# A change to a kernel

A Trainium2 kernel in raw Bass. Each change is traced through the code before it is run; then its result is given, and at the end why.

## The inputs

From the reference program:

~~~python
D_MODEL = 1024
BATCH = 1
SEQ = 512
DEPTH = 2
DEC_BATCH = 1
DEC_SEQ = 64
PAST_LEN = 128
CHUNK = 64
LEFT_CHUNKS = 8
BAND_PAST = LEFT_CHUNKS * CHUNK
BAND = BAND_PAST + CHUNK
N_HEADS = 16
HEAD_DIM = D_MODEL // N_HEADS
REL_CLIP = 128
N_REL = 2 * REL_CLIP + 1
CONV_WIDTH = 31
CONV_STATE = CONV_WIDTH - 1
N_GROUPS = 4
EXPERTS_PER_GROUP = 8
N_EXPERTS = N_GROUPS * EXPERTS_PER_GROUP
TOP_K_IN_GROUP = 2
D_EXPERT = D_MODEL // 4
N_MIXERS = 2
N_ATTN_LAYERS = (DEPTH + 1) // 2
N_CONV_LAYERS = DEPTH // 2
RMS_EPS = 1e-6
LN_EPS = 1e-5
KV_KEEP = min(BAND_PAST, PAST_LEN)
kernel_name = 'streaming_chunkattn_conformerconv_hmoe'
_drawn_inputs = setup_inputs
def setup_inputs(seed: int = 0) -> dict:
    key = jax.random.key(seed)
    ks = jax.random.split(key, 26)
    f32 = jnp.float32
    D = D_MODEL
    A, C, L = N_ATTN_LAYERS, N_CONV_LAYERS, DEPTH
    def nrm(k, shape, scale):
        return jax.random.normal(k, shape, f32) * scale
    return {
        'x_prompt': nrm(ks[0], (BATCH, SEQ, D), 1.0),
        'x_sample': nrm(ks[1], (DEC_BATCH, DEC_SEQ, D), 1.0),
        'cache_attn_k': nrm(ks[2], (A, DEC_BATCH, KV_KEEP, N_HEADS, HEAD_DIM), 1.0),
        'cache_attn_v': nrm(ks[3], (A, DEC_BATCH, KV_KEEP, N_HEADS, HEAD_DIM), 1.0),
        'cache_conv': nrm(ks[4], (C, DEC_BATCH, CONV_STATE, D), 0.5),
        'norm_mix': 1.0 + nrm(ks[5], (L, D), 0.05),
        'norm_ffn': 1.0 + nrm(ks[6], (L, D), 0.05),
        'norm_final': 1.0 + nrm(ks[7], (D,), 0.05),
        'w_qkv': nrm(ks[8], (A, D, 3 * D), D ** -0.5),
        'w_o': nrm(ks[9], (A, D, D), D ** -0.5),
        'rel_table': nrm(ks[10], (A, N_HEADS, N_REL), 0.5),
        'w_pw1': nrm(ks[11], (C, D, 2 * D), D ** -0.5),
        'b_pw1': nrm(ks[12], (C, 2 * D), 0.02),
        'w_dw': nrm(ks[13], (C, CONV_WIDTH, D), CONV_WIDTH ** -0.5),
        'b_dw': nrm(ks[14], (C, D), 0.02),
        'ln_g': 1.0 + nrm(ks[15], (C, D), 0.05),
        'ln_b': nrm(ks[16], (C, D), 0.02),
        'w_pw2': nrm(ks[17], (C, D, D), D ** -0.5),
        'b_pw2': nrm(ks[18], (C, D), 0.02),
        'w_group': nrm(ks[19], (L, D, N_GROUPS), D ** -0.5),
        'b_group': nrm(ks[20], (L, N_GROUPS), 0.01),
        'w_router': nrm(ks[21], (L, D, N_EXPERTS), D ** -0.5),
        'b_router': nrm(ks[22], (L, N_EXPERTS), 0.01),
        'w_gate': nrm(ks[23], (L, N_EXPERTS, D, D_EXPERT), D ** -0.5),
        'w_up': nrm(ks[24], (L, N_EXPERTS, D, D_EXPERT), D ** -0.5),
        'w_down': nrm(ks[25], (L, N_EXPERTS, D_EXPERT, D), D_EXPERT ** -0.5),
    }
def setup_inputs(seed=0):
    import zlib
    import numpy as np
    out = dict(_drawn_inputs(seed))
    spreads = {}
    factors = {'ln_b': 2.939}
    for name, (base, spread) in spreads.items():
        noise = np.random.default_rng([zlib.crc32(name.encode()), seed]).standard_normal(out[name].shape)
        drawn = base * np.exp(spread * noise) if base else spread * noise
        out[name] = __import__('jax').numpy.asarray(drawn.astype(out[name].dtype))
    for name, factor in factors.items():
        out[name] = (out[name] * factor).astype(out[name].dtype)
    return out
~~~

## The kernel

This version passes the check below. Parts that the changes do not touch are left out, as marked.

~~~python
from contextlib import ExitStack
import concourse.bass as bass
from concourse import mybir
F32 = mybir.dt.float32
I32 = mybir.dt.int32
ALU = mybir.AluOpType
ACT = mybir.ActivationFunctionType
AX = mybir.AxisListType
P = 128
ROWS64 = 64
BIG = 3.0e38
class Steps:
    def __init__(self, engine, sem):
        self.engine, self.sem, self.base, self.count = engine, sem, 0, 0
    def done(self, instruction):
        instruction.then_inc(self.sem, 1)
        self.count += 1
        self.engine.wait_ge(self.sem, self.base + self.count)
    def behind(self, instruction):
        instruction.then_inc(self.sem, 1)
        self.count += 1
        self.engine.wait_ge(self.sem, self.base + self.count - 1)
# ... lines 23 to 28 left out
def encoder(nc, x_prompt, x_sample, cache_attn_k, cache_attn_v, cache_conv,
            norm_mix, norm_ffn, norm_final, w_qkv, w_o, rel_rev,
# ... lines 31 to 33 left out
    SEQ, D = x_prompt.shape[1:]
    DEC = x_sample.shape[1]
    TOKENS = SEQ + DEC
    TILES = SEQ // P + 1
    rows = [P] * (TILES - 1) + [DEC]
    C = D // P
# ... lines 40 to 43 left out
    TAPS = w_dw.shape[1]
    STATE = TAPS - 1
    GROUPS = w_group.shape[2]
    EXPERTS = w_router.shape[2]
# ... lines 48 to 57 left out
    RC = GROUPS + EXPERTS
    assert HD == CHUNK == DEC and HEADS * HD == D and KEEP == P and C == 8 and FC == 2
    SCALE = float(HD) ** -0.5
    KCOLS = SEQ + KEEP + DEC
    WIN = 2 * P
    EXT = P - 1 + WIN
    SPAN = STATE + SEQ + STATE + DEC
    OUTS = SPAN - STATE
    COPIES = P // HEADS
    STEPS = TILES
    with ExitStack() as ctx:
        def sb(name, shape, dt=F32):
            return ctx.enter_context(nc.sbuf_tensor(name, shape, dt))
        def sem(name):
            return ctx.enter_context(nc.semaphore(name))
        psum = ctx.enter_context(nc.psum_tensor("bank", [P, 8, 512], F32))
        bank = [psum[:, i, :] for i in range(8)]
# ... lines 75 to 82 left out
        xt_flat = arena[:, TILES * D:2 * TILES * D]
        ring = sb("ring", [P, 2, 2 * 3 * C * FE])
        work = sb("work", [P, 5952])
        gain = sb("gain", [P, 2, D])
        ident = sb("ident", [P, P])
        ones = sb("ones", [P, P])
        lower = sb("lower", [P, P])
# ... lines 90 to 95 stand in the diff
        warm = sb("warm", [P, 1])
        ln_eps = sb("ln_eps", [P, 1])
        cand = sb("cand", [P, EXPERTS])
        pen = sb("pen", [P, GROUPS])
        held = sb("held", [P, 2, EXPERTS])
        hot = sb("hot", [P, 2, TILES, EXPERTS])
        picked = sb("picked", [P, TILES, EXPERTS])
        before = sb("before", [P, TILES, EXPERTS])
# ... lines 104 to 142 left out
        gate_w = sb("gate_w", [P, 2, TILES])
        soft = sb("soft", [P, 3, 3, 2])
        rank_hot = qcmp_flat[:, 0:2 * CAP].rearrange("p (k r) -> p k r", k=2)
        expert_tok = qcmp_flat[:, 2 * CAP:2 * CAP + 2 * EXPERTS].rearrange("p (k e) -> p k e", k=2)
        xn = xn_flat[:].rearrange("p (j d) -> p j d", j=TILES)
# ... lines 148 to 154 stand in the diff
        y_at = [[ring[:, 1, (TILES * k + j) * D:(TILES * k + j + 1) * D] for j in range(TILES)] for k in range(2)]
        GU_SLOTS = 3
        EARLY_PAIRS = EPAIRS - 2
        FAR_FIRST = 2 * ((4 * C * FE - TILES * D + D - 1) // D)
        def cut(flat, sizes):
            out, at = [], 0
            for n in sizes:
                out.append(flat[:, at:at + n])
                at += n
            assert at <= flat.shape[1], (at, flat.shape)
            return out
        W3 = 3 * C * P
        part = cut(ring[:, 0, :], [W3, W3] + [TOKENS + DEC, KCOLS, (TILES + 1) * P] * 2 + [2 * SEQ])
# ... lines 168 to 192 left out
        ysb = [part[7], gain[:, 1, :]]
# ... lines 194 to 216 left out
        raw = gain[:, 1, :]
        DIAGS = P * (LAST_PE - 8)
        diag_flat = sb("diag", [P, DIAGS])
        tails = [a[:, C * TOKENS:C * TOKENS + 4 * P] for a in (xn_flat, xt_flat)] + [diag_flat[:]]
        diag = [tails[k // 4][:, k % 4 * P:(k % 4 + 1) * P] for k in range(LAST_PE)]
        sq = xt_flat[:, 0:C * TOKENS].rearrange("p (c t) -> p c t", c=C)
        x_in = [sem(f"x_in{j}") for j in range(TILES)]; small_in = sem("small_in"); gain_in = sem("gain_in"); consts = sem("consts")
        rel_in = sem("rel_in"); rel_ext = sem("rel_ext"); bias_in = sem("bias_in")
        bias_masked = sem("bias_masked"); zeros_in = sem("zeros_in"); wo_in = sem("wo_in")
        rooted = sem("rooted"); normed = sem("normed")
        turned = sem("turned"); turn_ev_a = sem("turn_ev_a"); turn_ev_d = sem("turn_ev_d")
        dve_steps = sem("dve_steps"); act_steps = sem("act_steps"); pool_steps = sem("pool_steps")
        wv_in = sem("wv_in"); wa_in = [sem(f"wa_in{s}") for s in range(2)]; vc_in = [sem(f"vc_in{s}") for s in range(2)]
        q_mm = sem("q_mm"); k_mm = sem("k_mm"); small_mm = sem("small_mm"); v_mm = sem("v_mm"); v4_mm = sem("v4_mm")
        q_ev = sem("q_ev"); k_ev = sem("k_ev"); small_ev = sem("small_ev"); v_ev = sem("v_ev"); v4_ev = sem("v4_ev")
        score_mm = sem("score_mm"); score_free = sem("score_free"); maxed = sem("maxed"); exped = sem("exped")
# ... lines 233 to 239 stand in the diff
        tabbed = sem("tabbed"); tabled = sem("tabled"); x_out = sem("x_out"); gathered = [sem(f"gathered{j}") for j in range(TILES)]
        combined = sem("combined")
        class ExpertSems:
            def __init__(self, tag, slots=2):
                two = lambda n: [sem(f"{tag}_{n}{s}") for s in range(slots)]
                self.y_free = sem(f"{tag}_y_free") if slots == 1 else None
                self.x_in, self.dn_in, self.y_out = two("x_in"), two("dn_in"), two("y_out")
                self.gu_in = [sem(f"{tag}_gu_in{s}") for s in range(slots if slots == 1 else GU_SLOTS)]
                (self.xt_mm, self.xt_ev_a, self.xt_ev_d, self.gu_mm, self.silu, self.hid, self.ht_mm, self.ht_ev,
                 self.dn_mm, self.y_ev_a, self.y_ev_d) = (
                    sem(f"{tag}_{n}") for n in ("xt_mm", "xt_ev_a", "xt_ev_d", "gu_mm", "silu", "hid", "ht_mm", "ht_ev",
                                                "dn_mm", "y_ev_a", "y_ev_d"))
        base = ExpertSems("ex")
        extras = [ExpertSems(f"ov{l}", 1) for l in range(LAYERS)]
        extra_end = sem("extra_end")
        raw_in = sem("raw_in"); raw_mm = sem("raw_mm"); raw_ev = sem("raw_ev")
        wp_in = [sem(f"wp_in{s}") for s in range(2)]; w2_in = sem("w2_in")
        glu_mm = sem("glu_mm"); sig_done = sem("sig_done"); glu_done = sem("glu_done");
# ... lines 258 to 265 stand in the diff
            r = rows[j]
            wait_x(act, n, j)
            out = junk[0:r, :] if n % 2 else xn[0:r, j, :]
            steps.done(nc.scalar.activation(out, x[0:r, j, :], ACT.Square, accum_out=ss[0:r, 0, j:j + 1]))
            nc.scalar.activation(ss[0:r, 1, j:j + 1], ss[0:r, 0, j:j + 1], ACT.Sqrt, bias=eps[0:r, :],
                                 scale=1.0 / D).then_inc(rooted, 1)
        def norm_dve(dve, steps, n, j):
            r = rows[j]
            dve.wait_ge(rooted, TILES * n + j + 1)
            steps.done(nc.vector.reciprocal(ss[0:r, 2, j:j + 1], ss[0:r, 1, j:j + 1]))
            if j == 0:
                dve.wait_ge(gain_in, 16 * (n + 1))
            wait_x(dve, n, j)
            out = (xf if n % 2 else xn)[0:r, j, :]
            nc.vector.scalar_tensor_tensor(out, x[0:r, j, :], ss[0:r, 2, j:j + 1], gain[0:r, 0, :], ALU.mult,
                                           ALU.mult).then_inc(normed, 1)
# ... lines 282 to 292 stand in the diff
                                         ident[0:r, 0:r])
            mm.then_inc(turned, 1)
        def turn_copy(eng, copy, n, j, half, done):
            r, at = rows[j], TILES * n + j
            if n == 1 and j == 0:
                for s in range(2):
                    eng.wait_ge(kv_out[s], 64 * PAIRS // 2 + 16)
            eng.wait_ge(turned, at + 1)
            src = bank[TURN_BANKS[at % 2][half]][:].rearrange("p (c t) -> p c t", c=4)
            dst = xw if n % 2 else xt
            copy(dst[:, 4 * half:4 * half + 4, j * P:j * P + r], src[:, :, 0:r]).then_inc(done, 1)
        def turn_act(act, n, j):
            turn_copy(act, nc.scalar.copy, n, j, 0, turn_ev_a)
        def turn_dve(dve, n, j):
            turn_copy(dve, nc.vector.tensor_copy, n, j, 1, turn_ev_d)
        def norms_act(act, steps, n):
# ... lines 309 to 318 stand in the diff
                    combine_dve(dve, steps, n // 2 - 1, j)
                if 1 <= j <= TILES:
                    norm_dve(dve, steps, n, j - 1)
                if j >= 2 and n < 2 * LAYERS:
                    turn_dve(dve, n, j - 2)
        def wait_x(eng, n, j):
            if n == 0:
                eng.wait_ge(x_in[j], 16)
            elif n % 2:
                eng.wait_ge(proj_ev, 2 * TILES * (n // 2) + 2 * (j + 1))
# ... lines 329 to 332 left out
        def xt_tile(c, j):
            return xt[:, c, j * P:j * P + rows[j]]
        def project_pe(pe, l, act_t, w, ready):
            LAST = TILES - 1
            def half(j, h, between):
                at = 2 * TILES * l + 2 * j + h
                if 2 * j + h >= 2:
                    pe.wait_ge(proj_ev, at - 1)
                if l == j == 0:
                    nc.tensor.matmul(bank[h][:], act_t[:, C - 1, 0:P], w[:, C - 1, h * HALF:(h + 1) * HALF],
                                     start=False, stop=True).then_inc(proj_mm, 1)
                    return
                for c in range(C):
# ... lines 346 to 349 left out
                    mm = nc.tensor.matmul(bank[3 + h][0:rows[j], :], act_t[:, c, j * P:j * P + rows[j]],
                                          w[:, c, h * HALF:(h + 1) * HALF], start=c == 0, stop=c == C - 1)
                mm.then_inc(proj_mm, 1)
            def both_halves():
                pe.wait_ge(proj_ev, 2 * TILES * l + 2 * LAST - 1)
                for c in range(C):
# ... lines 356 to 361 left out
                    for h in range(2):
                        mm = nc.tensor.matmul(bank[3][h * DEC:(h + 1) * DEC, :], act_t[:, c, SEQ:TOKENS],
                                              w[:, c, h * HALF:(h + 1) * HALF], start=c == 0, stop=c == C - 1)
                        if c == C - 1:
                            mm.then_inc(proj_mm, 1)
# ... lines 367 to 378 left out
            turn_pe(pe, 2 * l + 1, LAST)
            logits_pe(pe, l, LAST)
            ranks_pe(pe, l, LAST - 1)
            table_pe(pe, l, LAST - 1)
            ranks_pe(pe, l, LAST)
# ... lines 384 to 389 stand in the diff
                src = bank[3][h * DEC:(h + 1) * DEC, :] if j == LAST else bank[h if l == j == 0 else 3 + h][0:r, :]
# ... lines 391 to 397 stand in the diff
                    r = rows[j]
                    steps.done(nc.vector.tensor_tensor(x[0:r, j, :], x[0:r, j, :], bias_row[0:r, :], ALU.add))
                add(j, 0)
# ... lines 401 to 409 stand in the diff
                    turn_dve(dve, 2 * l + 1, j - 1)
                    if j >= 3:
                        table_dve(dve, steps, l, j - 3)
                    for part in range(3):
                        choose_dve(dve, steps, l, j - 1, part)
                add(j, 1)
                norm_dve(dve, steps, 2 * l + 1, j)
# ... lines 417 to 426 left out
        def step(t):
            i = t - 1
            if i < 0:
                return None, DEC, KEEP + DEC, SEQ, SEQ
# ... lines 431 to 434 left out
        def attn_pe(pe):
            def project(n, s, k, piece):
# ... lines 437 to 468 left out
                if piece == "v4":
                    pe.wait_ge(k_ev, 2 * n + 2)
                    for c in range(C // 2):
                        for e in range(2):
                            mm = nc.tensor.matmul(bank[1][e * DEC:(e + 1) * DEC, 0:P], xt_tile(2 * c + e, TILES - 1),
# ... lines 474 to 504 left out
            def values(n, s, k, t):
# ... lines 506 to 508 left out
                if t == 0:
# ... lines 510 to 512 left out
                    for j, m in ((TILES, KEEP), (TILES - 1, DEC)):
                        for h in range(2):
                            hd = slice(h * HD, (h + 1) * HD)
                            at = 0 if j == TILES else DEC
                            mm = nc.tensor.matmul(bank[2][hd, 0:DEC], vv[s][0:m, j, hd], pt[0:m, h, at:at + DEC],
# ... lines 518 to 529 left out
            def key_rows(n, s):
                pe.wait_ge(os_ev, n + 1)
                nc.tensor.transpose(bank[2][:, 0:P], kt[s][:, SEQ - KEEP:SEQ], ident[:, :])
                nc.tensor.transpose(bank[2][0:DEC, P:2 * P], kt[s][:, SEQ:TOKENS], ident[:, :]).then_inc(krow_mm, 1)
# ... lines 534 to 576 left out
            def first_value(j):
                pe.wait_ge(turn_ev_a, j + 1)
                pe.wait_ge(turn_ev_d, j + 1)
                if j == 0:
                    pe.wait_ge(wv_in, 16)
                    pe.sem_inc(wa_in[0], 16)
                last = j == TILES - 1
# ... lines 584 to 611 left out
        def attn_act(act, steps):
            def query_copy(n, s, h):
                act.wait_ge(q_mm, 2 * n + h + 1)
                nc.scalar.activation(qt[s][:, h * HT:(h + 1) * HT], bank[h][:, 0:HT], ACT.Copy, scale=SCALE).then_inc(q_ev, 1)
            def small_copy(n, s):
                act.wait_ge(small_mm, n + 1)
                nc.scalar.copy(kt[s][:, TOKENS:KCOLS], bank[2][:, P:2 * P]).then_inc(small_ev, 1)
            def key_row_copy(n, s, k):
# ... lines 620 to 622 left out
                nc.scalar.copy(k_rows[0:DEC, s, 1, :], bank[2][0:DEC, P:2 * P]).then_inc(krow_ev, 1)
# ... lines 624 to 631 left out
            def pt_copy(n, t):
                i, q, nk, q0, k0 = step(t)
                act.wait_ge(pt_mm, n * STEPS + t + PT_LEAD + 1)
                if i is None:
                    nc.scalar.copy(pt[:, :, 0:DEC], psum[:, 5:7, 0:DEC])
                    nc.scalar.copy(pt[0:DEC, :, DEC:2 * DEC], psum[0:DEC, 5:7, DEC:2 * DEC]).then_inc(pt_ev, 1)
                else:
                    nc.scalar.copy(pt[:, :, 0:nk], psum[:, 5:7, 0:nk]).then_inc(pt_ev, 1)
# ... lines 640 to 655 left out
            act.sem_inc(pt_ev, PT_LEAD)
            act.sem_inc(pt_mm, PT_LEAD)
            act.sem_inc(last_done, FREE)
            for m in (base, *extras):
                act.sem_inc(m.xt_ev_a, FREE)
                act.sem_inc(m.y_ev_a, FREE)
# ... lines 662 to 670 left out
        def attn_dve(dve, steps):
# ... lines 672 to 679 left out
            def value4_copy(n, s, k, b=1):
                dve.wait_ge(v4_mm, 2 * (n + 1))
                dve.wait_ge(kv_out[s], 64 * k + 16)
                rows4 = vv[s][0:DEC, TILES - 1, :]
                steps.done(V.tensor_copy(rows4, bank[b][DEC:2 * DEC, 0:P]))
                V.tensor_tensor(rows4, rows4, bank[b][0:DEC, 0:P], ALU.add).then_inc(v4_ev, 1)
            def add_bias(n, t):
# ... lines 687 to 692 left out
                here = lambda at, size: bias_pairs[0:q, dyn(n, 1), :, at:at + size].rearrange("p a h m -> p (a h) m")
                if i is None:
                    V.tensor_tensor(prob[0:q, b, :, KEEP:nk], psum[0:q, 3:5, 0:DEC], here(KEEP, DEC), ALU.add)
                    V.tensor_tensor(prob[0:q, b, :, 0:KEEP], psum[0:q, 3:5, DEC:nk], here(0, KEEP),
                                    ALU.add).then_inc(score_free, 1)
                else:
                    near = min(nk, WIN)
                    far = nk - near
                    if far:
                        V.tensor_tensor(prob[0:q, b, :, 0:far], psum[0:q, 3:5, 0:far],
                                        here(0, 1).to_broadcast([q, 2, far]), ALU.add)
# ... lines 704 to 707 left out
            def normalise(n, t):
# ... lines 709 to 711 left out
                steps.done(V.reciprocal(soft[0:q, b, 2, :], soft[0:q, b, 1, :]))
                for h in range(2):
                    ins = V.tensor_scalar(prob[0:q, b, h, 0:nk], prob[0:q, b, h, 0:nk], soft[0:q, b, 2, h:h + 1], None,
                                          ALU.mult)
                ins.then_inc(probs, 1)
            def sample_copy(n):
                dve.wait_ge(os_mm, n + 1)
                V.tensor_copy(xn_flat[:, dyn(n * TOKENS + SEQ, DEC)], bank[2][:, 0:DEC]).then_inc(os_ev, 1)
# ... lines 720 to 738 left out
            dve.sem_inc(score_free, SC_LEAD)
            for begins_free in (op_ev, *(x for m in (base, *extras) for x in (m.xt_ev_d, m.y_ev_d, m.hid))):
                dve.sem_inc(begins_free, FREE)
# ... lines 742 to 758 left out
        def attn_sync(sp):
# ... lines 760 to 770 left out
            sp.dma_start(bias_rows.rearrange("(i c) h m -> (c h) i m", c=COPIES),
                         rel_sb[:, 0:EXT].unsqueeze(1).to_broadcast([P, P // COPIES, EXT])).then_inc(bias_in, 16)
# ... lines 773 to 787 left out
        def attn_pool(pool):
            def store(n, s):
# ... lines 790 to 792 left out
                for src, dst in ((k_rows[:, s, 0, :], kp_out[0, 0]), (vv[s][:, TILES - 2, :], vp_out[0, 0])):
                    pool.dma_start(heads2d(dst)[:, cols(n)], src).then_inc(kv_out[s], 16)
                for src, dst in ((k_rows[0:DEC, s, 1, :], ks_out[0, 0]), (vv[s][0:DEC, TILES - 1, :], vs_out[0, 0])):
                    pool.dma_start(heads2d(dst)[KEEP - DEC:KEEP, cols(n)], src).then_inc(kv_out[s], 16)
            pool.wait_ge(bias_in, 32)
            pool.memset(bias[0:CHUNK, :, WIN - CHUNK:WIN], -BIG).then_inc(bias_masked, 1)
            zeros = lambda a: gain[:, 1, :].unsqueeze(1).to_broadcast([P, a, D])
# ... lines 800 to 802 left out
            rest_rows = slice(PAIRS * few, SLOTS // P)
            for s in range(2):
                pool.dma_start(y_rows[:, rest_rows, s * HALF:(s + 1) * HALF],
                               zeros(SLOTS // P - PAIRS * few)[:, :, 0:HALF]).then_inc(base.y_out[s], 16)
            with pool.Fori(0, PAIRS // 2) as it:
                for s in range(2):
                    store(2 * it + s, s)
                    pool.dma_start(y_rows[:, dyn((2 * it + s) * few, few), :], zeros(few)).then_inc(zeros_in, 16)
        def logits_at(j):
            return bank[4 if j >= TILES - 2 else 5][0:rows[j], 0:RC]
        def logits_pe(pe, l, j):
# ... lines 814 to 820 stand in the diff
                pe.wait_ge(proj_ev, 2 * TILES * l + 2 * (j + 1))
            elif TILES * l + j >= 1:
                pe.wait_ge(picks, TILES * l + j)
                if j >= 2:
                    pe.wait_ge(tabled, TILES * l + j - 1)
            for c in range(C):
                mm = nc.tensor.matmul(logits_at(j), xw[:, c, j * P:j * P + rows[j]], router_w[:, c, :],
                                      start=c == 0, stop=c == C - 1)
            mm.then_inc(route_mm, 1)
        def ranks_pe(pe, l, j):
            out = bank[6][:, j * EXPERTS:(j + 1) * EXPERTS]
            last = j == TILES - 1
# ... lines 833 to 838 left out
            if last:
                nc.tensor.matmul(bank[7][:, 0:EXPERTS], ones[:], before[:, j, :], start=True, stop=False)
                nc.tensor.matmul(bank[7][:, 0:EXPERTS], ones[:], picked[:, j, :], start=False, stop=True).then_inc(ranks, 1)
        def table_pe(pe, l, j):
            r, out = rows[j], bank[5][:, RC:RC + EPAIRS]
# ... lines 844 to 855 left out
        def choose_dve(dve, steps, l, j, part):
            V, do, r = nc.vector, steps.done, rows[j]
            t = lambda i: tok[0:r, i, j:j + 1]
            lg, le = logits[0:r, j, 0:GROUPS], logits[0:r, j, GROUPS:RC]
            kept, second_of, some = held[0:r, 0, :], held[0:r, 1, :], cand[0:r, :]
# ... lines 861 to 867 stand in the diff
                do(V.tensor_scalar(pen[0:r, :], few, t(1), -BIG, ALU.not_equal, ALU.mult))
                return
            grouped = lambda a: a.rearrange("p (g e) -> p g e", g=GROUPS)
            if part == 1:
                do(V.tensor_tensor(grouped(kept), grouped(le), pen[0:r, :].unsqueeze(2).to_broadcast([r, GROUPS, PER_GROUP]),
                                   ALU.add))
                do(V.tensor_reduce(t(2), kept, AX.X, ALU.max))
                do(V.scalar_tensor_tensor(some, kept, t(2), down_iota[0:r, :], ALU.is_equal, ALU.mult))
# ... lines 876 to 878 left out
            do(V.scalar_tensor_tensor(second_of, hot[0:r, 0, j, :], -BIG, kept, ALU.mult, ALU.add))
            do(V.tensor_reduce(t(4), second_of, AX.X, ALU.max))
            do(V.scalar_tensor_tensor(some, second_of, t(4), down_iota[0:r, :], ALU.is_equal, ALU.mult))
# ... lines 882 to 891 left out
        def slots_dve(dve, steps, l, j):
            V, do, r = nc.vector, steps.done, rows[j]
            do(V.tensor_scalar(expert_tok[0:r], hot[0:r, :, j, :], token_no[0:r, j:j + 1], None, ALU.mult))
            dve.wait_ge(ranked, TILES * l + j + 1)
            do(V.tensor_copy(rank_sb[:, j, :], bank[6][:, j * EXPERTS:(j + 1) * EXPERTS]))
            dve.sem_inc(placed, 1)
            do(V.tensor_tensor(at_slot[0:r, :, j, :], hot[0:r, :, j, :],
                               rank_sb[0:r, j, :].unsqueeze(1).to_broadcast([r, 2, EXPERTS]), ALU.mult))
            do(V.tensor_reduce(slot_f[0:r, :, j], at_slot[0:r, :, j, :], AX.X, ALU.add))
            V.tensor_tensor(rank_hot[0:r], r_iota[0:r, :].unsqueeze(1).to_broadcast([r, 2, CAP]),
                            slot_f[0:r, :, j].unsqueeze(2).to_broadcast([r, 2, CAP]), ALU.is_equal).then_inc(routed, 1)
        def table_dve(dve, steps, l, j):
            V, do, here = nc.vector, steps.done, bank[5][:, RC:RC + EPAIRS]
# ... lines 905 to 909 left out
            if j == TILES - 1:
                do(V.tensor_scalar(no_tok[:], held_tok[:], 0.0, float(2 * SLOTS), ALU.is_equal, ALU.mult))
                do(V.scalar_tensor_tensor(tok_at[:], held_tok[:], -1.0, no_tok[:], ALU.add, ALU.add))
                do(V.tensor_tensor(slot_at[:], slot_no[:], no_tok[:], ALU.add))
            dve.sem_inc(tabled, 1)
        def router_dve(dve, steps, l):
            V, do = nc.vector, steps.done
            def over_tiles(a):
                return a.unsqueeze(1).to_broadcast([P, TILES, EXPERTS])
# ... lines 919 to 921 left out
            do(V.tensor_tensor(qcmp, bank[7][:, 0:EXPERTS].unsqueeze(2).to_broadcast([P, EXPERTS, MAXQ]),
                               qrow[:].unsqueeze(1).to_broadcast([P, EXPERTS, MAXQ]), ALU.is_gt))
            do(V.tensor_reduce(more_tiles[:], qcmp, AX.X, ALU.add))
            do(V.tensor_tensor_scan(ends[:, 1:1 + EXPERTS], more_tiles[:], zero_e[:], 0.0, ALU.add, ALU.add))
            do(V.scalar_tensor_tensor(shift[:], ends[:, 0:EXPERTS], float(CAP), more_row[:], ALU.mult, ALU.add))
            do(V.tensor_tensor(place[:, 0, :, :], rank, over_tiles(first_row[:]), ALU.add))
            do(V.scalar_tensor_tensor(place[:, 1, :, :], rank, float(CAP), over_tiles(shift[:]), ALU.is_ge, ALU.mult))
            do(V.tensor_tensor(place[:, 0, :, :], place[:, 0, :, :], place[:, 1, :, :], ALU.add))
            do(V.tensor_tensor(at_slot[:], hot[:], place[:, 0, :, :].unsqueeze(1).to_broadcast([P, 2, TILES, EXPERTS]),
                               ALU.mult))
            do(V.tensor_reduce(slot_f[:], at_slot[:], AX.X, ALU.add))
            do(V.tensor_copy(slot[:], slot_f[:]))
            do(V.scalar_tensor_tensor(far_f[:], slot_f[:], float(EXPERTS * CAP), far_row[:, 0:2 * TILES].rearrange(
                "p (k j) -> p k j", k=2), ALU.is_lt, ALU.mult))
            do(V.tensor_tensor(far_f[:], far_f[:], slot_f[:], ALU.add))
            V.tensor_scalar(far_slot[:], far_f[:], float(-EXPERTS * CAP), None, ALU.add).then_inc(far_routed, 1)
            do(V.tensor_tensor(ocmp[:], orow[:].unsqueeze(2).to_broadcast([P, OVER, EXPERTS]),
                               ends[:, 1:1 + EXPERTS].unsqueeze(1).to_broadcast([P, OVER, EXPERTS]), ALU.is_ge))
# ... lines 940 to 946 left out
            dve.sem_inc(further_known, 1)
            far = far_row[:, 0:2 * TILES].rearrange("p (k j) -> p k j", k=2)
            for part, op in ((early_slot, ALU.is_ge), (late_slot, ALU.is_lt)):
                do(V.scalar_tensor_tensor(far_f[:], slot_f[:], float(EARLY_PAIRS * P), far, op, ALU.mult))
                do(V.tensor_tensor(part[:], far_f[:], slot_f[:], ALU.add))
            dve.sem_inc(further_known, 1)
            V.tensor_tensor(gexp[:], logits[:, :, 0:GROUPS], tok[:, 0, :].unsqueeze(2).to_broadcast([P, TILES, GROUPS]),
# ... lines 954 to 959 left out
            do(V.tensor_tensor(tok[:, 8, :], tok[:, 8, :], tok[:, 7, :], ALU.mult))
            do(V.reciprocal(gate_w[:, 0, :], tok[:, 8, :]))
            do(V.tensor_tensor(gate_w[:, 1, :], gate_w[:, 0, :], tok[:, 6, :], ALU.mult))
        def experts_pool(pool, l):
# ... lines 964 to 968 left out
                                        None, bounds_check=EXPERTS * CAP - 1,
                                        oob_is_err=False).then_inc(base.y_out[local % 2], 16)
            def far_rows(j, k):
                pool.indirect_dma_start(x_over, bass.IndirectOffsetOnAxis(far_slot[0:rows[j], k, j:j + 1], 0),
                                        xf[0:rows[j], j, :], None, bounds_check=OVER * CAP - 1, oob_is_err=False).then_inc(
# ... lines 974 to 979 stand in the diff
                rows_in(local)
            far = [(j, k) for j in range(TILES) for k in range(2)]
            pool.wait_ge(far_routed, l + 1)
            for n in range(FAR_FIRST):
                far_rows(*far[n])
# ... lines 985 to 1008 left out
        def y_rows_in(pool, j, k, part):
            pool.indirect_dma_start(y_at[k][j][0:rows[j], :], None, y_sorted,
                                    bass.IndirectOffsetOnAxis(part[0:rows[j], k, j:j + 1], 0),
# ... lines 1012 to 1020 left out
        def combine_dve(dve, steps, l, j):
            r = rows[j]
            dve.wait_ge(gathered[j], landed(j, l + 1))
            steps.done(nc.vector.scalar_tensor_tensor(x[0:r, j, :], y_at[0][j][0:r, :], gate_w[0:r, 0, j:j + 1],
                                                      x[0:r, j, :], ALU.mult, ALU.add))
            nc.vector.scalar_tensor_tensor(x[0:r, j, :], y_at[1][j][0:r, :], gate_w[0:r, 1, j:j + 1],
                                           x[0:r, j, :], ALU.mult, ALU.add).then_inc(combined, 1)
# ... lines 1028 to 1063 left out
        def ex_turn_copy(eng, copy, m, i, s, half, done):
            eng.wait_ge(m.xt_mm, i + 1)
            copy(xte[s][:, 4 * half:4 * half + 4, :], bank[half][:].rearrange("p (c r) -> p c r", c=4)).then_inc(done, 1)
# ... lines 1067 to 1070 left out
        def ex_hid_dve(dve, m, i, s):
            dve.wait_ge(m.silu, i + 1)
            nc.vector.tensor_tensor(hid, sg, bank[2 + s][:, FE:2 * FE], ALU.mult).then_inc(m.hid, 1)
# ... lines 1074 to 1076 left out
        def ex_y_copy(eng, copy, m, i, s, k, half, done):
# ... lines 1078 to 1082 left out
            copy(ysb[s][:, half * HALF:(half + 1) * HALF], bank[5 + half][:]).then_inc(done, 1)
# ... lines 1084 to 1114 left out
        def experts_act(act, l):
            ex_turn_copy(act, nc.scalar.copy, base, EPAIRS * l, 0, 0, base.xt_ev_a)
            router_act(act, l)
            def body(i, s, k, local, more):
                ex_silu_act(act, base, i, s)
                if more:
                    ex_turn_copy(act, nc.scalar.copy, base, i + 1, (s + 1) % 2, 0, base.xt_ev_a)
                ex_y_copy(act, nc.scalar.copy, base, i, s, k, 0, base.y_ev_a)
            turns(body, l)
            extra = extras[l]
            def further(i):
                ex_turn_copy(act, nc.scalar.copy, extra, i, 0, 0, extra.xt_ev_a)
                ex_silu_act(act, extra, i, 0)
                ex_y_copy(act, nc.scalar.copy, extra, i, 0, i, 0, extra.y_ev_a)
# ... lines 1129 to 1144 left out
        def gu_load(sp, l, p, which=(0, 1)):
            s = p % GU_SLOTS
            for w in which:
                src = (w_gate, w_up)[w]
                sp.dma_start(wgu[s][:, w, :, :, :].rearrange("p e c f -> p e (c f)"),
                             src[l, 2 * p:2 * p + 2].rearrange("e (p c) f -> p e (c f)", c=C)).then_inc(base.gu_in[s], 16)
# ... lines 1151 to 1153 left out
        def first_loads(sp, l, s):
# ... lines 1155 to 1159 left out
                dn_load(sp, l, s, s)
            if s == 1:
                def x_store(j):
                    sp.wait_ge(normed, TILES * (2 * l + 1) + j + 1)
                    sp.dma_start(x_rows[j * P:j * P + rows[j], :], xf[0:rows[j], j, :]).then_inc(x_out, 16)
# ... lines 1165 to 1173 stand in the diff
                dn_load(sp, l, s, s)
        def experts_sync(sp, l):
            if l == 1:
                sp.wait_ge(proj_ev, 2 * TILES * (l + 1))
                dn_load(sp, l, 1, 1)
            def loads(local):
                i = EPAIRS * l + local
                down_first = local >= GU_SLOTS
                if local + GU_SLOTS < EPAIRS and not down_first:
                    sp.wait_ge(base.gu_mm, i + 1)
                    gu_load(sp, l, local + GU_SLOTS)
# ... lines 1185 to 1187 left out
                if local + GU_SLOTS < EPAIRS and down_first:
                    gu_load(sp, l, local + GU_SLOTS)
            extra = extras[l]
            def extra_loads(o):
                sp.wait_ge(far_scattered, 16 * (2 * TILES - FAR_FIRST) * (l + 1))
                sp.dma_start(xe[0], rows_of(x_over, o)).then_inc(extra.x_in[0], 16)
                with sp.If(tiles - 2 * o < 2):
                    sp.sem_inc(extra.gu_in[0], 32)
                    sp.sem_inc(extra.dn_in[0], 16)
# ... lines 1197 to 1199 left out
            def expert_load(o, e):
                    expert = sp.value_load(over_expert[0:1, dyn(2 * o + e, 1)], min_val=0, max_val=EXPERTS - 1)
                    for w, src in enumerate((w_gate, w_up)):
                        sp.dma_start(wgu[GU_SLOTS - 1][:, w, e, :, :].rearrange("p c f -> p (c f)"),
                                     src[l, dyn(expert, 1)].rearrange("e (p c) f -> p (e c f)", c=C)).then_inc(extra.gu_in[0], 16)
                    sp.dma_start(wdn[0][:, e, :, :].rearrange("p c n -> p (c n)"),
                                 w_down[l, dyn(expert, 1)].rearrange("e (p c) n -> p (e c n)", c=FC)).then_inc(extra.dn_in[0], 16)
            def extra_store(o):
# ... lines 1208 to 1211 left out
                sp.sem_inc(extra.y_free, 1)
            sp.wait_ge(x_out, 16 * TILES * (l + 1))
            sp.wait_ge(far_first, 16 * FAR_FIRST * (l + 1))
            gu_load(sp, l, 2, (1,))
            sp.dma_start(gain[:, 0, :], broadcast(norm_mix[l + 1] if l + 1 < LAYERS else norm_final)).then_inc(gain_in, 16)
# ... lines 1217 to 1225 left out
            sp.sem_inc(extra.y_free, FREE)
# ... lines 1227 to 1234 left out
            sp.sem_inc(extra_end, 1)
# ... lines 1236 to 1268 left out
        def conv_pe(pe):
# ... lines 1270 to 1288 left out
            pe.wait_ge(turn_ev_d, TILES * 2 + HALF_TILES)
# ... lines 1290 to 1294 left out
            pe.wait_ge(turn_ev_d, TILES * 3)
# ... lines 1296 to 1332 left out
        def conv_act(act, steps):
            act.wait_ge(raw_mm, 1)
            nc.scalar.copy(chan, bank[5][:, 0:C * NV].rearrange("p (c v) -> p c v", c=C)).then_inc(raw_ev, 1)
            act.wait_ge(raw_mm, 2)
            nc.scalar.copy(state, bank[6][:, 0:C * STATE].rearrange("p (c k) -> p c k", c=C)).then_inc(raw_ev, 1)
# ... lines 1338 to 1349 left out
            def last(n, s):
                act.wait_ge(glu_done, 2 * n + 2 + GLU_LEAD)
                nc.scalar.copy(last_flat[:, dyn(2 * n * STATE, STATE)], u[s][:, SEQ:SEQ + STATE])
                nc.scalar.copy(last_flat[:, dyn((2 * n + 1) * STATE, STATE)], u[s][:, SPAN - STATE:SPAN]).then_inc(last_done, 1)
            def products(n, s, some):
                for m in some:
# ... lines 1356 to 1360 left out
                    nc.scalar.activation(out, u[s][:, m:m + OUTS], ACT.Copy, scale=cvec[s][:, m:m + 1]).then_inc(prod_done, 1)
            act.sem_inc(side_done, SIDE_LEAD)
# ... lines 1363 to 1389 left out
            nc.scalar.activation(sig[:, SEQ:TOKENS], bank[7][:, 0:DEC], ACT.Sqrt, bias=ln_eps[:]).then_inc(std_done, 1)
            for c in range(C):
                act.wait_ge(scaled, c + 1)
                nc.scalar.activation(dw[:, c, :], dw[:, c, :], ACT.Silu, bias=chan[:, c, TAPS + 2:TAPS + 3],
                                     scale=chan[:, c, TAPS + 1:TAPS + 2]).then_inc(swished, 1)
# ... lines 1395 to 1399 left out
        def conv_pool(pool):
            def chunk(n, s, more):
# ... lines 1402 to 1410 left out
                for at, end, m in ((0, SEQ, SEQ), (SEQ, OUTS, DEC)):
                    out = xn_flat[:, dyn(n * TOKENS + at, m)]
# ... lines 1413 to 1421 left out
        def conv_dve(dve, steps):
            V = nc.vector
            dve.sem_inc(conv_done, CONV_LEAD)
            dve.sem_inc(glu_done, GLU_LEAD)
            dve.sem_inc(prod_done, PROD_LEAD)
            for s in range(2):
                steps.done(V.memset(u[s][:, 0:STATE], 0.0))
            def gated(n, s, h, banks=NEXT_GLU):
# ... lines 1430 to 1434 left out
                if h == 0:
                    V.scalar_tensor_tensor(u[s][:, STATE:STATE + GT], bank[banks[0][0]][:, 0:GT], a, sig[:, 0:GT],
                                           ALU.add, ALU.mult).then_inc(glu_done, 1)
                    return
                V.scalar_tensor_tensor(u[s][:, STATE + GT:STATE + SEQ], bank[banks[1][0]][:, 0:SEQ - GT], a, sig[:, GT:SEQ], ALU.add,
                                       ALU.mult)
                V.scalar_tensor_tensor(u[s][:, SPAN - DEC:SPAN], bank[banks[1][0]][:, SEQ - GT:GT], a, sig[:, SEQ:TOKENS],
                                       ALU.add, ALU.mult).then_inc(glu_done, 1)
                dve.wait_ge(glu_done, 2 * n + 2 + GLU_LEAD)
            def taps(n, s, more):
                first = SIDE if more else LAST_DVE
                w = lambda t: cvec[s][:, t:t + 1]
                src = lambda t: u[s][:, t:t + OUTS]
                dve.wait_ge(conv_done, n + CONV_LEAD)
                steps.done(V.tensor_scalar(acc[0], src(first), w(first), cvec[s][:, TAPS:TAPS + 1], ALU.mult, ALU.add))
                steps.behind(V.tensor_scalar(acc[1], src(first + 1), w(first + 1), None, ALU.mult))
                for t in range(first + 2, TAPS - 1):
                    a = acc[(t - first) % 2]
                    steps.behind(V.scalar_tensor_tensor(a, src(t), w(t), a, ALU.mult, ALU.add))
# ... lines 1454 to 1457 left out
                outs = [(xn_flat[:, dyn(n * TOKENS + at, m)], slice(end - m, end), m)
                        for at, end, m in ((0, SEQ, SEQ), (SEQ, OUTS, DEC))]
                for out, cut_, m in outs:
                    ins = V.scalar_tensor_tensor(out, u[s][:, t + cut_.start:t + cut_.stop], w(t), a[:, cut_], ALU.mult, ALU.add)
# ... lines 1462 to 1478 left out
            for k in range(LAST_PE):
                t = LAST_SIDE + k
                ins = V.tensor_scalar(diag[k], ident[:], chan[:, C - 1, t:t + 1], None, ALU.mult)
# ... lines 1482 to 1493 left out
            for c in range(C):
                V.tensor_tensor(dw[:, c, 0:SEQ], dw[:, c, 0:SEQ], bank[0][:], ALU.subtract)
                V.tensor_tensor(dw[:, c, SEQ:TOKENS], dw[:, c, SEQ:TOKENS], bank[1][:, 0:DEC], ALU.subtract).then_inc(centred, 1)
            dve.wait_ge(std_done, 1)
            steps.done(V.reciprocal(sig[:], sig[:]))
            for c in range(C):
                V.tensor_tensor(dw[:, c, :], dw[:, c, :], sig[:], ALU.mult).then_inc(scaled, 1)
# ... lines 1501 to 1505 left out
        def _(sp):
            sp.dma_start(rel_sb[:, P - 1:P - 1 + WIN],
                         rel_rev[0, :, 0:WIN].unsqueeze(0).to_broadcast([COPIES, HEADS, WIN])).then_inc(rel_in, 16)
            for j in range(TILES):
                src = x_prompt[0, j * P:(j + 1) * P, :] if j < TILES - 1 else x_sample[0]
                sp.dma_start(x[0:rows[j], j, :], src).then_inc(x_in[j], 16)
                if j == 0:
                    sp.dma_start(gain[:, 0, :], broadcast(norm_mix[0])).then_inc(gain_in, 16)
            attn_sync(sp)
            for l in range(LAYERS):
                if l == 1:
                    conv_first(sp)
                sp.wait_ge(normed, TILES * (2 * l + 1))
# ... lines 1519 to 1524 stand in the diff
                    conv_sync(sp)
                    sp.wait_ge(conv_done, C + CONV_LEAD)
                    sp.dma_start(b2, broadcast(b_pw2[0])).then_inc(b2_in, 16)
                    sp.wait_ge(last_ev, 1)
                    sp.dma_start(cp_out[0, 0], last_rows[0:STATE, :]).then_inc(out_done, 16)
                    sp.dma_start(cs_out[0, 0], last_rows[STATE:2 * STATE, :]).then_inc(out_done, 16)
                    sp.wait_ge(out_done, 32)
# ... lines 1532 to 1535 left out
            for j in range(TILES):
                sp.wait_ge(normed, TILES * 2 * LAYERS + j + 1)
                dst = y_prompt[0, j * P:(j + 1) * P, :] if j < TILES - 1 else y_sample[0]
                sp.dma_start(dst, xn[0:rows[j], j, :]).then_inc(out_done, 16)
            sp.wait_ge(out_done, 16 * (TILES + 2))
        @block.gpsimd
        def _(pool):
# ... lines 1543 to 1545 left out
            pool.sem_inc(consts, 1)
            for t, fill, cmp, pat, mult, b in ((ident, 1.0, ALU.not_equal, [[-1, P]], 1, 0),):
                steps.done(pool.memset(t[:], 0.0))
                pool.affine_select(out=t[:], in_=t[:], compare_op=cmp, fill=fill, base=b, pattern=pat,
                                   channel_multiplier=mult).then_inc(consts, 1)
            pool.wait_ge(rel_in, 16)
            pool.tensor_copy(rel_sb[:, 0:P - 1], rel_sb[:, P - 1:P].to_broadcast([P, P - 1])).then_inc(rel_ext, 1)
# ... lines 1553 to 1556 left out
            steps.done(pool.memset(gain[:, 1, :], 0.0))
            for s in range(2):
                steps.done(pool.memset(qt[s][:, TOKENS:TOKENS + DEC], 0.0))
            steps.done(pool.memset(logits[:], 0.0))
# ... lines 1561 to 1568 left out
            steps.done(pool.tensor_scalar(first_row[:], up_i[:, 0:EXPERTS], float(CAP), None, ALU.mult))
            steps.done(pool.tensor_scalar(more_row[:], down_iota[:], -1.0, float(CAP), ALU.add, ALU.mult))
            steps.done(pool.tensor_scalar(qrow[:], orow[:, 1:1 + MAXQ], float(CAP), None, ALU.mult))
# ... lines 1572 to 1575 left out
            pool.sem_inc(consts, CONSTS - 2)
            pool.dma_start(heads2d(ks_out[0, 0])[0:KEEP - DEC, :], heads2d(cache_attn_k[0, 0])[DEC:KEEP, :]).then_inc(kv_out[0], 16)
            pool.dma_start(heads2d(vs_out[0, 0])[0:KEEP - DEC, :], heads2d(cache_attn_v[0, 0])[DEC:KEEP, :]).then_inc(kv_out[1], 16)
# ... lines 1579 to 1624 left out
_INS = ['x_prompt', 'x_sample', 'cache_attn_k', 'cache_attn_v', 'cache_conv', 'norm_mix', 'norm_ffn', 'norm_final',
# ... lines 1626 to 1650 left out
~~~

## The check

Each version is built for the chip and then run in the instruction-level simulator with its race detector on. The run must end, and the outputs must be finite and agree with the reference within bounds. A version can fail by a data race, a semaphore race, a deadlock, NaN or inf, wrong values, a read of memory that it has not written, or a refusal by the build. The simulator fills memory that was never written with NaN and refuses most reads of bytes that still belong to an earlier tile. The race detector takes semaphore waits and drains, with what follows from them, as order. Queue order serves between TensorE's matmuls and transposes, except in the row-tile case below; on another engine it does not order a compute instruction's write after an earlier compute instruction's read, whatever the distance. It also counts as data races, when nothing orders them, two engines on one PSUM bank and 32-partition quadrant, reads included; two matmuls from different row tiles of one tiling mode into one bank and quadrant; and two Pool instructions in which different Q7 cores both read or both write the same 16 partitions, the cores being counted from each operand's start partition. A wait on an engine's compute instruction covers its earlier compute instructions. Most reads of SBUF or PSUM bytes last written under another tensor's name are refused, padding included.

## Change 1, to the kernel above

~~~diff
--- before.py
+++ after.py
@@ -90,6 +90,7 @@
         mean_w = sb("mean_w", [P, P])
         router_w = sb("router_w", [P, C, RC])
         router_b = sb("router_b", [P, RC])
+        gain_pc = sb("gain_pc", [P, C])
         logits = sb("logits", [P, TILES, RC])
         ss = sb("ss", [P, 3, TILES])
         eps = sb("eps", [P, 1])
@@ -148,7 +149,7 @@
         xn_pc = xn_flat[:].rearrange("p (j q c) -> p j c q", j=TILES, c=C)
         xt = xt_flat[:, 0:C * TOKENS].rearrange("p (c t) -> p c t", c=C)
         xf = xt_flat[:].rearrange("p (j d) -> p j d", j=TILES)
-        xf_pc = xt_flat[:].rearrange("p (j q c) -> p j c q", j=TILES, c=C)
+        x_pc = x[:].rearrange("p j (q c) -> p j c q", c=C)
         xw = work[:, 0:C * TOKENS].rearrange("p (c t) -> p c t", c=C)
         junk = work[:, C * TOKENS:C * TOKENS + D]
         EARLY_TILES = 4 * C * FE // D - TILES
@@ -233,7 +234,7 @@
         probs = sem("probs"); pt_mm = sem("pt_mm"); pt_ev = sem("pt_ev"); os_mm = sem("os_mm"); os_ev = sem("os_ev")
         op_mm = sem("op_mm"); op_ev = sem("op_ev"); krow_mm = sem("krow_mm"); krow_ev = sem("krow_ev")
         kv_out = [sem(f"kv_out{s}") for s in range(2)]
-        proj_mm = sem("proj_mm"); proj_ev = sem("proj_ev")
+        router_scaled = sem("router_scaled"); last_scaled = sem("last_scaled"); proj_mm = sem("proj_mm"); proj_ev = sem("proj_ev")
         route_mm = sem("route_mm"); gates_max = sem("gates_max"); gates_exp = sem("gates_exp"); picks = sem("picks"); ranks = sem("ranks"); summed = sem("summed")
         routed = sem("routed"); ranked = sem("ranked"); placed = sem("placed"); far_routed = sem("far_routed")
         far_first = sem("far_first"); far_scattered = sem("far_scattered"); further_known = sem("further_known"); b2_in = sem("b2_in")
@@ -258,8 +259,8 @@
         u_filled = sem("u_filled"); last_done = sem("last_done"); conv_done = sem("conv_done"); prod_done = sem("prod_done"); side_done = sem("side_done")
         last_mm = sem("last_mm"); last_ev = sem("last_ev")
         mean_mm = sem("mean_mm"); centred = sem("centred"); sq_done = sem("sq_done"); var_mm = sem("var_mm")
-        var_ev = sem("var_ev"); std_done = sem("std_done"); scaled = sem("scaled"); swished = sem("swished")
-        y_ready = sem("y_ready"); out_done = sem("out_done")
+        std_done = sem("std_done"); scaled = sem("scaled"); swished = sem("swished")
+        out_done = sem("out_done")
         dyn = bass.ds
         FREE = 1
         def norm_act(act, steps, n, j):
@@ -282,11 +283,14 @@
         TURN_BANKS = ((0, 1), (2, 7))
         def turn_pe(pe, n, j):
             r, at = rows[j], TILES * n + j
-            pe.wait_ge(normed, at + 1)
+            if n % 2:
+                pe.wait_ge(proj_ev, 2 * TILES * (n // 2) + 2 * (j + 1))
+            else:
+                pe.wait_ge(normed, at + 1)
             if at >= 2:
                 pe.wait_ge(turn_ev_a, at - 1)
                 pe.wait_ge(turn_ev_d, at - 1)
-            src = xf_pc if n % 2 else xn_pc
+            src = x_pc if n % 2 else xn_pc
             for c in range(C):
                 b = bank[TURN_BANKS[at % 2][c // 4]]
                 mm = nc.tensor.transpose(b[:, (c % 4) * P:(c % 4) * P + r], src[0:r, j, c, :],
@@ -309,10 +313,16 @@
             for j in range(TILES + 1):
                 if j >= 1 and n % 2:
                     turn_act(act, n, j - 1)
+                    if j >= TILES - 1:
+                        turn_copy(act, nc.scalar.copy, n, j - 1, 1, turn_ev_d)
                 if j < TILES:
                     norm_act(act, steps, n, j)
                 if j >= 1 and n % 2 == 0 and n < 2 * LAYERS:
                     turn_act(act, n, j - 1)
+            if n % 2:
+                act.wait_ge(last_scaled, 2 * (n // 2) + 1)
+                nc.scalar.activation(xf[0:DEC, TILES - 1, :], x[0:DEC, TILES - 1, :], ACT.Copy,
+                                     scale=ss[0:DEC, 2, TILES - 1:TILES]).then_inc(last_scaled, 1)
         def norms_dve(dve, steps, n):
             for j in range(TILES + 2):
                 if n > 0 and j < TILES:
@@ -384,6 +394,9 @@
             table_pe(pe, l, LAST)
         def project_dve(dve, steps, l, bias_row):
             LAST = TILES - 1
+            dve.wait_ge(small_in, 80 * (l + 1))
+            nc.vector.tensor_tensor(router_w[:], router_w[:], gain_pc[:].unsqueeze(2).to_broadcast([P, C, RC]),
+                                    ALU.mult).then_inc(router_scaled, 1)
             def add(j, h):
                 dve.wait_ge(proj_mm, 2 * TILES * l + 2 * j + h + 1)
                 r, cols = rows[j], slice(h * HALF, (h + 1) * HALF)
@@ -391,7 +404,6 @@
                 nc.vector.tensor_tensor(x[0:r, j, cols], x[0:r, j, cols], src, ALU.add).then_inc(proj_ev, 1)
             for j in range(TILES):
                 if j == LAST:
-                    turn_dve(dve, 2 * l + 1, j - 1)
                     table_dve(dve, steps, l, j - 3)
                     slots_dve(dve, steps, l, j - 2)
                 if bias_row is not None:
@@ -401,9 +413,10 @@
                 if j == LAST:
                     add(j, 1)
                     choose_dve(dve, steps, l, j - 1, 0)
-                    norm_dve(dve, steps, 2 * l + 1, j)
                     choose_dve(dve, steps, l, j - 1, 1)
-                    turn_dve(dve, 2 * l + 1, j)
+                    dve.wait_ge(rooted, TILES * (2 * l + 1) + j + 1)
+                    steps.done(nc.vector.reciprocal(ss[0:rows[j], 2, j:j + 1], ss[0:rows[j], 1, j:j + 1]))
+                    dve.sem_inc(last_scaled, 1)
                     choose_dve(dve, steps, l, j - 1, 2)
                     continue
                 if j >= 1:
@@ -814,7 +827,7 @@
             pe.wait_ge(turn_ev_a, TILES * (2 * l + 1) + j + 1)
             pe.wait_ge(turn_ev_d, TILES * (2 * l + 1) + j + 1)
             if j == 0:
-                pe.wait_ge(small_in, 64 * (l + 1))
+                pe.wait_ge(router_scaled, l + 1)
             if j == TILES - 1:
                 pe.wait_ge(picks, TILES * l + j - 1)
             elif j == TILES - 2:
@@ -861,7 +874,8 @@
             few = down_iota[0:r, EXPERTS - GROUPS:EXPERTS]
             if part == 0:
                 dve.wait_ge(route_mm, TILES * l + j + 1)
-                do(V.tensor_tensor(logits[0:r, j, :], logits_at(j), router_b[0:r, :], ALU.add))
+                do(V.scalar_tensor_tensor(logits[0:r, j, :], logits_at(j), ss[0:r, 2, j:j + 1], router_b[0:r, :], ALU.mult,
+                                          ALU.add))
                 do(V.tensor_reduce(t(0), lg, AX.X, ALU.max))
                 do(V.scalar_tensor_tensor(some[:, 0:GROUPS], lg, t(0), few, ALU.is_equal, ALU.mult))
                 do(V.tensor_reduce(t(1), some[:, 0:GROUPS], AX.X, ALU.max))
@@ -974,6 +988,10 @@
                     far_first if 2 * j + k < FAR_FIRST else far_scattered, 16)
             if l == 0:
                 pool.wait_ge(zeros_in, 16 * (PAIRS + 1))
+            last = xf[0:DEC, TILES - 1, :]
+            pool.wait_ge(gain_in, 16 * (2 * l + 2))
+            pool.wait_ge(last_scaled, 2 * (l + 1))
+            pool.tensor_tensor(last, last, gain[0:DEC, 0, :], ALU.mult).then_inc(normed, 1)
             pool.wait_ge(x_out, 16 * TILES * (l + 1))
             pool.wait_ge(tabled, TILES * (l + 1))
             for local in range(2):
@@ -1165,9 +1183,8 @@
                 for j in range(TILES - 1):
                     x_store(j)
                 sp.wait_ge(proj_mm, 2 * TILES * (l + 1))
-                gu_load(sp, l, 1, (0,))
+                gu_load(sp, l, 1)
                 x_store(TILES - 1)
-                gu_load(sp, l, 1, (1,))
                 gu_load(sp, l, 2, (0,))
             if s == 0:
                 gu_load(sp, l, 0)
@@ -1519,6 +1536,7 @@
                 sp.dma_start(gain[:, 0, :], broadcast(norm_ffn[l])).then_inc(gain_in, 16)
                 for src, dst in ((w_group[l], router_w[:, :, 0:GROUPS]), (w_router[l], router_w[:, :, GROUPS:RC])):
                     sp.dma_start(dst, src.rearrange("(p c) n -> p c n", c=C)).then_inc(small_in, 16)
+                sp.dma_start(gain_pc[:], norm_ffn[l].rearrange("(p c) -> p c", c=C)).then_inc(small_in, 16)
                 for src, dst in ((b_group[l], router_b[:, 0:GROUPS]), (b_router[l], router_b[:, GROUPS:RC])):
                     sp.dma_start(dst, broadcast(src)).then_inc(small_in, 16)
                 if l == 1:
~~~

### Trace

**Step 1. Hunks in order.**
- New SBUF tensor `gain_pc` [P, 8], 32 bytes per partition.
- `xf_pc` is replaced by `x_pc`, a view of `x`.
- New semaphores `router_scaled` and `last_scaled`; `var_ev` and `y_ready` go.
- `turn_pe` for odd n waits `proj_ev` instead of `normed` and transposes `x`.
- `norms_act`, odd n: ACT takes half 1 of tiles 3 and 4 (incrementing `turn_ev_d`), then writes the scaled last tile of `xf`.
- `project_dve`: scales `router_w` in place by `gain_pc`; drops `turn_dve` for tiles 3 and 4 and `norm_dve` for tile 4; keeps a reciprocal and increments `last_scaled`.
- `logits_pe`: j=0 waits `router_scaled`.
- `choose_dve` part 0 multiplies the logits by `ss[.., 2, j]`.
- `experts_pool`: Pool multiplies the last tile by `gain` and increments `normed`.
- `first_loads`: both halves of `gu_load(sp, l, 1)` precede the last `x_store`.
- Sync: one more DMA on `small_in`.

**Step 2. Arithmetic and layout.** `x_pc` puts channel d = q*8 + c in block c, partition q. `router_w` and `gain_pc` are both loaded "(p c)", so partition p, column c is the same channel. Logits of raw x times gain-scaled weights, then times 1/rms, equal the former logits. For tiles 0 to 3, `norm_dve(j)` writes `ss[.., 2, j]` with `steps.done` before `choose_dve(j)`. For tile 4 the explicit reciprocal does so. The new `scalar_tensor_tensor` has one PSUM tensor input and SBUF scalar and in1; the Trainium skill's PSUM page allows VectorE one PSUM tensor input, so it is legal.

**Step 3. `small_in` and `gain_pc`.** Five DMAs add 80 per layer, and DVE waits `80 * (l + 1)`. The layer 1 reload sits behind `normed >= 15`, later than every layer 0 use on DVE and PE. `router_scaled` orders PE behind the in-place product. `router_b` arrives under the same 80. No race here.

**Step 4. Does `last_scaled` admit a second increment to one wait?** DVE takes it to 2l+1; ACT waits for that and takes it to 2l+2; Pool waits `2 * (l + 1)`. Layer 1 gives 3 and 4. It is a strict chain, and `sem_inc` by DVE follows `steps.done` of the reciprocal. `normed` gets its tenth increment from Pool behind that chain, so after DVE's `norm_dve(3)`. Single meaning at each value.

**Step 5. Pool product and `gain`.** `gain_in` counts 16 for norm_mix[0] and 32 for norm_ffn[0]; in layer 1 it counts 48 and 64. Pool waits 32 and 64. The next overwrite of `gain[:, 0, :]` waits `x_out` for all five stores, the last of which waits Pool's `normed`. Operands are all in SBUF, so GpSimd may take them.

**Step 6. Two engines on `turn_ev_d`: can ACT's tile 3 count stand for DVE's tile 2?** In `project_dve` at j=3, `turn_dve(2)` precedes `add(3, 1)`. `turn_pe(3)` waits `proj_ev >= 10l + 8`, which is that `add(3, 1)`. A wait on an engine's compute instruction covers its earlier compute instructions, so tile 2's increment precedes tile 3's transpose and ACT's copy of it. Tile 4 follows on ACT. The counts keep their order.

**Step 7. Transpose banks.** For n=1, at = 5..9: banks (2,7), (0,1), (2,7), (0,1), (2,7). `turn_pe` waits both copies of at-2. Banks 0 and 1 were read by `add(0, h)` at l=0, covered by `proj_ev`. The former `normed` wait also covered ACT through `rooted`; `proj_ev` covers DVE only. The visible ACT reads of banks 2 and 7 are the key-row copies, whose PE-side ordering is left out, and the conv `Sqrt`, which DVE waits for by `std_done`. ACT's remaining lines there are left out, so nothing is concluded.

**Step 8. `first_loads`.** The removed order puts half 1 of `gu_load(.., 1)` only behind `proj_mm >= 10(l+1)`, where half 0 already stood. The addresses of `wgu[1]` are in left-out lines; this place is undecided and not relied on.

**Step 9. Removed DVE copies: what went with them?** `turn_dve(dve, 2 * l + 1, j)` at j=LAST stood after `choose_dve(j - 1, 0)` and `choose_dve(j - 1, 1)`. Its `turn_ev_d` increment therefore also told PE that tile 3's choice, parts 0 and 1, was done. That information disappears. Who needed it? `logits_at(j)` is `bank[4 if j >= TILES - 2 else 5]`: tiles 3 and 4 both use bank 4, columns 0:36, rows 0:128 and 0:64.

**Step 10. The waits of `logits_pe(4)`, l=0.** `turn_ev_a >= 10`, `turn_ev_d >= 10`, and `picks >= TILES * l + j - 1` = 3. The general case waits `picks >= j` before tile j reuses tile j-1's bank, so `picks` counts one per finished tile, and 3 covers tiles 0 to 2 only. Tile 3's reader is `choose_dve(3, 0)`, whose first instruction reads `logits_at(3)`. Part 0 is printed whole and increments no semaphore but DVE's own steps.

**Step 11. Do the new `turn_ev_d` increments cover that read?** Increments 9 and 10 are now ACT's. ACT's tile 4 copies wait `turned`, hence `turn_pe(4)`, which waits `proj_ev >= 10`. The tenth `proj_ev` is `add(4, 1)`, and DVE order is `add(j, 1)`, then `choose_dve(j - 1, 0)`. Hence the chain stops one instruction before the read. `norm_act(4)` waits the same `proj_ev`. `last_scaled`, which follows the choice, is waited for by ACT only after all the turn copies. No PE wait sees it before `logits_pe(4)`.

**Step 12. Could a PE instruction in between close it?** `turn_pe(LAST)` is directly followed by `logits_pe(LAST)`, and `ranks_pe(LAST - 1)` comes after. The lines just above them are left out. Part 0 itself signals nothing to PE, so only an unseen wait on a signal from tile 3's later parts would help. DVE reads bank 4, all quadrants, while PE may write bank 4, quadrants 0 and 1, with nothing ordering them. The skill's PSUM page calls any two engines on one bank and quadrant a collision.

**Step 13. Deadlock glance.** DVE's `choose_dve(3, 0)` waits `route_mm` 4, from `logits_pe(3)`, which needs ACT's tile 3 copies; those need `proj_ev` 8, already given. ACT then needs `proj_ev` 10, given by `add(4, 1)` before the choice. No cycle appears.

**Step 14. Weighing.** The arithmetic, counts and Pool chain hold. The lost order between tile 3's logit read and tile 4's logit matmul in bank 4 exists in the first layer already and does not depend on timing for a detector. The forecast is a data race on PSUM bank 4, with the left-out PE lines as the only reservation.

Verdict before the run: it fails with a data race (chance of passing: 9 in 100).

### Result

The version failed with a data race.

~~~text
PsumBankConflict: PSUM bank conflict (core 0): PE WRITE(bank) and the earlier DVE READ(bank) both use PSUM bank 4, partitions 0-31, and nothing orders them: the earlier instruction is DVE instruction #386 and engine PE is only synchronized with DVE instructions through #385.
Prior Instruction I-3275 : DVE TensorScalarPtr wait:S[route_mm]>=4 out=[dt.float32@logits_set+108:[[180, 128], [1, 36]]] in=[dt.float32@bank_set+2048:[[4096, 128], [1, 36]], dt.float32@ss_set+13:[[15, 128], [1, 1]], dt.float32@router_b_set:[[36, 128], [1, 36]]] op0=AluOpType.mult reverse0=False op1=AluOpType.add reverse1=False apply_transpose=False is_tensor_scalar_addr=False is_scalar_tensor_tensor=True is_tensor_tensor_scan=False negate_second_output=False  update:S[dve_steps]++1
Current Instruction I-5724 :  PE Matmult wait:S[picks]>=3 out=[dt.float32@bank_set+2048:[[4096, 64], [1, 36]]] in=[dt.float32@router_w_set:[[288, 128], [1, 36]], dt.float32@work_set+512:[[5952, 128], [1, 64]]] start_tensor_calc=True stop_tensor_calc=False tile_size=(128, 64) tile_position=(0, 0) 
~~~

## Trying a fix

Steps 9 to 12 found this: DVE #386 is the bank 4 read in `choose_dve(3, 0)`, and PE I-5724, behind `picks` 3, is `logits_pe(4)`, ordered only through #385. PE needs a DVE signal after that read; `last_scaled` already is one.

~~~diff
--- before.py
+++ after.py
@@ -830,4 +830,5 @@
                 pe.wait_ge(router_scaled, l + 1)
             if j == TILES - 1:
+                pe.wait_ge(last_scaled, 2 * l + 1)
                 pe.wait_ge(picks, TILES * l + j - 1)
             elif j == TILES - 2:
~~~

DVE raises `last_scaled` to 2l+1 after waiting for the reciprocal, hence after parts 0 and 1 of tile 3's choice, where the removed `turn_dve` stood. ACT's increment follows that one, so the count is unambiguous. The reciprocal needs `norm_act(4)`, not tile 4's logits, so no cycle appears. The earlier load of `wgu[1]` half 1, whose address is not printed, and layer 1 could still hide a fault. Chance of passing: 80 in 100.

The patched version passed the check.

With this one read ordered, the check finds no other fault in either layer. The message shows the fault in layer 0 only; the printed waits are the same in layer 1. The patched version was not run on a chip. The patch cures the fault and keeps every part of the change. The wait orders more than the bank needs: `last_scaled` also stands behind part 1 and the reciprocal, as the removed `turn_dve` did. By the same reasoning a DVE signal raised right after part 0, and waited for by PE, would order the read too; that was not run.

## Why change 1 failed

The rule is the check's and the Trainium skill's PSUM page's: two engines on one bank and quadrant must be ordered, reads included. Before the change, `norm_dve` for tile 4 also followed part 0, so `turn_pe` got the order from `normed` too. On a chip the order is equally missing: an overlap would raise `PSUM_COLLISION` with mostly wrong reads, and a late read would see tile 4's logits in partitions 0-63.

The trace in hindsight. Steps 9 to 11 decided it. Two statements of step 7 are false. It names the key-row copies and the conv `Sqrt` as the visible ACT reads of banks 2 and 7, but the printed `small_copy` also reads `bank[2][:, P:2 * P]` on ACT. It also says that `proj_ev` covers DVE only, but it covers what DVE has waited for as well: for j of 1 or more, `norm_dve(j - 1)` precedes `add(j, 1)` and waits `rooted`, so ACT is covered through `norm_act(j - 1)`. The forecast rests on neither.

Steps 7, 8 and 12 left doubts on unprinted lines. The message settles step 12: no unseen PE wait covers the read. The patched version keeps the ACT bank handover and the `gu_load` order of steps 7 and 8, so the check finds no fault there.

To carry over. When an instruction that signals is dropped or moves to another engine, or a wait is retargeted, list which earlier reads and writes on the old engine the signal also vouched for, and check all memory reused behind that wait, PSUM by bank and quadrant.
